# Mixer start and tile loop: PSUM banks of the first projections, the semaphore for the first value columns, and the order of the PE work

A Trainium2 kernel in raw Bass, reviewed for correctness before it was run.

## The reference

~~~python
import jax, jax.numpy as jnp
from jax import lax
import numpy as np
D_MODEL = 1024
BATCH = 1
SEQ = 512
DEPTH = 1
HEAD_DIM = 64
N_HEADS_SB = 8
N_HEADS_FOX = 8
D_SB = N_HEADS_SB * HEAD_DIM
D_FOX = N_HEADS_FOX * HEAD_DIM
D_MIX = D_SB + D_FOX
D_IN = 3 * D_SB + 3 * D_FOX + N_HEADS_FOX
D_FF = 2816
D_PLE = 256
BLOCK_Q = 128
EPS = 1e-6
FFN_RES_WEIGHT = 0.5
FORGET_BIAS_INIT = 3.0
kernel_name = "hybrid_stickbreak_fox_macaron_block"
def rms_norm(x, g):
    xf = x.astype(jnp.float32)
    y = xf * lax.rsqrt(jnp.mean(xf * xf, axis=-1, keepdims=True) + EPS)
    return (y * g.astype(jnp.float32)).astype(x.dtype)
def swiglu(h, w_gate, w_up, w_down):
    return (jax.nn.silu(h @ w_gate) * (h @ w_up)) @ w_down
def split_heads(t, n_heads):
    b, s, _ = t.shape
    return t.reshape(b, s, n_heads, HEAD_DIM).transpose(0, 2, 1, 3)
def merge_heads(t):
    b, h, s, d = t.shape
    return t.transpose(0, 2, 1, 3).reshape(b, s, h * d)
def stick_breaking_block(q_blk, k_pre, v_pre, q_start):
    n_q = q_blk.shape[2]
    n_k = k_pre.shape[2]
    z = jnp.einsum('bhqd,bhkd->bhqk', q_blk.astype(jnp.float32), k_pre.astype(jnp.float32)) * (HEAD_DIM ** -0.5)
    t_idx = q_start + jnp.arange(n_q)[:, None]
    s_idx = jnp.arange(n_k)[None, :]
    causal = s_idx < t_idx
    log_1m_beta = jnp.where(causal, jax.nn.log_sigmoid(-z), 0.0)
    tail = lax.cumsum(log_1m_beta, axis=3, reverse=True) - log_1m_beta
    a = jnp.where(causal, jnp.exp(jax.nn.log_sigmoid(z) + tail), 0.0)
    return jnp.einsum('bhqk,bhkd->bhqd', a, v_pre.astype(jnp.float32))
def forgetting_block(q_blk, k_pre, v_pre, fcum_q, fcum_k, q_start):
    n_q = q_blk.shape[2]
    n_k = k_pre.shape[2]
    logits = jnp.einsum('bhqd,bhkd->bhqk', q_blk.astype(jnp.float32), k_pre.astype(jnp.float32)) * (HEAD_DIM ** -0.5)
    logits = logits + fcum_q[..., :, None] - fcum_k[..., None, :]
    t_idx = q_start + jnp.arange(n_q)[:, None]
    s_idx = jnp.arange(n_k)[None, :]
    logits = jnp.where(s_idx <= t_idx, logits, -jnp.inf)
    w = jax.nn.softmax(logits, axis=-1)
    return jnp.einsum('bhqk,bhkd->bhqd', w, v_pre.astype(jnp.float32))
def token_mixer(h, w_in, b_forget, sb_group_g, fox_group_g, w_out):
    b, s, _ = h.shape
    proj = h @ w_in
    o = np.cumsum([0, D_SB, D_SB, D_SB, D_FOX, D_FOX, D_FOX, N_HEADS_FOX])
    q_sb = split_heads(proj[..., o[0]:o[1]], N_HEADS_SB)
    k_sb = split_heads(proj[..., o[1]:o[2]], N_HEADS_SB)
    v_sb = split_heads(proj[..., o[2]:o[3]], N_HEADS_SB)
    q_fx = split_heads(proj[..., o[3]:o[4]], N_HEADS_FOX)
    k_fx = split_heads(proj[..., o[4]:o[5]], N_HEADS_FOX)
    v_fx = split_heads(proj[..., o[5]:o[6]], N_HEADS_FOX)
    f_logit = proj[..., o[6]:o[7]].astype(jnp.float32) + b_forget.astype(jnp.float32)
    fcum = lax.cumsum(jax.nn.log_sigmoid(f_logit), axis=1).transpose(0, 2, 1)
    outs_sb, outs_fx = [], []
    for i in range(s // BLOCK_Q):
        s0 = i * BLOCK_Q
        s1 = s0 + BLOCK_Q
        outs_sb.append(stick_breaking_block(q_sb[:, :, s0:s1], k_sb[:, :, :s1], v_sb[:, :, :s1], s0))
        outs_fx.append(forgetting_block(q_fx[:, :, s0:s1], k_fx[:, :, :s1], v_fx[:, :, :s1],
                                        fcum[:, :, s0:s1], fcum[:, :, :s1], s0))
    o_sb = merge_heads(jnp.concatenate(outs_sb, axis=2))
    o_fx = merge_heads(jnp.concatenate(outs_fx, axis=2))
    merged = jnp.concatenate([rms_norm(o_sb, sb_group_g), rms_norm(o_fx, fox_group_g)], axis=-1)
    return merged.astype(h.dtype) @ w_out
def setup_inputs(seed: int = 0) -> dict:
    key = jax.random.key(seed)
    ks = iter(jax.random.split(key, 32))
    def dense(shape, fan_in):
        return jax.random.normal(next(ks), (DEPTH,) + shape, jnp.float32) * (fan_in ** -0.5)
    def gain(dim):
        return 1.0 + 0.02 * jax.random.normal(next(ks), (DEPTH, dim), jnp.float32)
    inp = {}
    inp["x"] = jax.random.normal(next(ks), (BATCH, SEQ, D_MODEL), jnp.float32)
    inp["p"] = jax.random.normal(next(ks), (DEPTH, BATCH, SEQ, D_PLE), jnp.float32)
    inp["ffn1_pre_g"] = gain(D_MODEL)
    inp["ffn1_w_gate"] = dense((D_MODEL, D_FF), D_MODEL)
    inp["ffn1_w_up"] = dense((D_MODEL, D_FF), D_MODEL)
    inp["ffn1_w_down"] = dense((D_FF, D_MODEL), D_FF)
    inp["ffn1_post_g"] = gain(D_MODEL)
    inp["mix_pre_g"] = gain(D_MODEL)
    inp["w_in"] = dense((D_MODEL, D_IN), D_MODEL)
    inp["b_forget"] = FORGET_BIAS_INIT + 0.5 * jax.random.normal(next(ks), (DEPTH, N_HEADS_FOX), jnp.float32)
    inp["sb_group_g"] = gain(D_SB)
    inp["fox_group_g"] = gain(D_FOX)
    inp["w_out"] = dense((D_MIX, D_MODEL), D_MIX)
    inp["mix_post_g"] = gain(D_MODEL)
    inp["ffn2_pre_g"] = gain(D_MODEL)
    inp["ffn2_w_gate"] = dense((D_MODEL, D_FF), D_MODEL)
    inp["ffn2_w_up"] = dense((D_MODEL, D_FF), D_MODEL)
    inp["ffn2_w_down"] = dense((D_FF, D_MODEL), D_FF)
    inp["ffn2_post_g"] = gain(D_MODEL)
    inp["ple_pre_g"] = gain(D_MODEL)
    inp["w_ple_gate"] = dense((D_MODEL, D_MODEL), D_MODEL)
    inp["w_ple_proj"] = dense((D_PLE, D_MODEL), D_PLE)
    inp["ple_post_g"] = gain(D_MODEL)
    return inp
def reference(x, p, ffn1_pre_g, ffn1_w_gate, ffn1_w_up, ffn1_w_down, ffn1_post_g,
              mix_pre_g, w_in, b_forget, sb_group_g, fox_group_g, w_out, mix_post_g,
              ffn2_pre_g, ffn2_w_gate, ffn2_w_up, ffn2_w_down, ffn2_post_g,
              ple_pre_g, w_ple_gate, w_ple_proj, ple_post_g):
    for i in range(DEPTH):
        f1 = swiglu(rms_norm(x, ffn1_pre_g[i]), ffn1_w_gate[i], ffn1_w_up[i], ffn1_w_down[i])
        x = x + FFN_RES_WEIGHT * rms_norm(f1, ffn1_post_g[i])
        m = token_mixer(rms_norm(x, mix_pre_g[i]), w_in[i], b_forget[i],
                        sb_group_g[i], fox_group_g[i], w_out[i])
        x = x + rms_norm(m, mix_post_g[i])
        f2 = swiglu(rms_norm(x, ffn2_pre_g[i]), ffn2_w_gate[i], ffn2_w_up[i], ffn2_w_down[i])
        x = x + FFN_RES_WEIGHT * rms_norm(f2, ffn2_post_g[i])
        gate = jax.nn.sigmoid(rms_norm(x, ple_pre_g[i]) @ w_ple_gate[i])
        e = gate * (p[i] @ w_ple_proj[i])
        x = x + rms_norm(e, ple_post_g[i])
    return x
_drawn_inputs = setup_inputs
def setup_inputs(seed=0):
    import zlib
    import numpy as np
    out = dict(_drawn_inputs(seed))
    spreads = {}
    factors = {'ffn1_pre_g': 3.938,
     'ffn1_post_g': 5.565,
     'mix_pre_g': 3.333,
     'sb_group_g': 23.919,
     'fox_group_g': 24.442,
     'mix_post_g': 12.32,
     'ffn2_pre_g': 24.019,
     'ffn2_post_g': 37.685,
     'ple_pre_g': 33.9,
     'ple_post_g': 24.111}
    for name, (base, spread) in spreads.items():
        noise = np.random.default_rng([zlib.crc32(name.encode()), seed]).standard_normal(out[name].shape)
        drawn = base * np.exp(spread * noise) if base else spread * noise
        out[name] = __import__('jax').numpy.asarray(drawn.astype(out[name].dtype))
    for name, factor in factors.items():
        out[name] = (out[name] * factor).astype(out[name].dtype)
    return out
~~~

## The kernel before

This version passed the check below.

Parts that the change does not touch are left out, as marked.

~~~python
import concourse.bass as bass
from concourse import mybir
from contextlib import ExitStack
P = 128
SEQ = 512
D = 1024
DC = D // P
FF = 2816
FC = FF // P
HEADS = 8
HD = 64
TILES = HEADS // 2
D_PLE = 256
TB = SEQ // P
EPS = 1e-6
MASKED = -1e30
GAINS = [("ffn1_pre_g", 8), ("ffn1_post_g", 8), ("mix_pre_g", 8), ("sb_group_g", 4), ("fox_group_g", 4),
         ("mix_post_g", 8), ("ffn2_pre_g", 8), ("ffn2_post_g", 8), ("ple_pre_g", 8)]
GAIN_AT = {}
GAIN_ROWS = 0
for _name, _rows in GAINS:
    GAIN_AT[_name] = GAIN_ROWS
    GAIN_ROWS += _rows
SLOTS = 4
STEP_UNITS = 8
STEPS = FC // 2
UP_UNITS = STEPS * STEP_UNITS
DOWN_UNITS = 2 * FC
TILE_UNITS = 12
PARTS = DC
PAIR_UNITS = 3
OUT_UNITS = PARTS + PAIR_UNITS * (DC // 2)
EARLY = 6
XIN_BANK = [4, 5, 6, 7] * 2
TAIL_STEPS = 2
BODY_STEPS = STEPS - TAIL_STEPS
TAIL_UNITS = 4 * TAIL_STEPS
PLE_UNITS = 20
U_UP = [0, UP_UNITS + DOWN_UNITS + TILES * TILE_UNITS + OUT_UNITS]
U_DOWN = [u + UP_UNITS for u in U_UP]
U_MIX = U_DOWN[0] + DOWN_UNITS
U_OUT = U_MIX + TILES * TILE_UNITS
U_PAIR = U_OUT + PARTS
PAIR_ORDER = [(0, 0), (1, 0), (0, 1), (0, 2), (1, 1), (1, 2), (2, 0), (2, 1), (2, 2), (3, 0), (3, 1), (3, 2)]
UNITS = U_DOWN[1] + DOWN_UNITS
MIX_PAIRS = [(3, 4), (2, 5), (0, 1)]
MIX_FIRST = [(2, 0), (2, 1), (2, 2), (3, 0), (3, 1), (3, 2), (0, 2), (0, 1), (1, 2), (0, 0), (1, 0), (1, 1)]
MIX_BANK = [0, 1, 7, 5, 6, 4]
Z_AT = {0: (0, 0, 512), 1: (1, 0, 384), 3: (1, 384, 128), 2: (2, 0, 256)}
Z_BANKS = [[0], [1, 3], [2]]
Z_W = [512, 512, 256]
Z_COLS = sum(Z_W)
PART_BANKS = [[(4,), (7, 4), (4,)], [(7,), (4, 0), (1,)]]
PART_AT = [[(0,), (1, 2), (3,)], [(4,), (5, 6), (7,)]]
PART_ROW = [2, 3, 4, 5, 6, 7, 0, 1]
EVICTED = PARTS - 2
T_PART = [2, 5]
BANK4_FREE = {2: 1, 3: 3, 5: 4}
L_AT = {3: (0, 0, 512), 2: (1, 0, 384), 0: (1, 384, 128), 1: (2, 0, 256)}
PROJ_BANK = [5, 6, 7, 4] * 2
GATE_BANK = [5, 6, 7, 4] * 2
XT_BANK = [1, 2, 3, 0] * 2
LAST_COLS = [slice(0, 256), slice(256, 512)]
LAST_BANK = 5
HALVES = [slice(0, 256), slice(256, 512)]
N_FFN1_PRE, N_FFN1_POST, N_MIX_PRE, N_SB, N_FOX, N_MIX_POST, N_FFN2_PRE, N_FFN2_POST, N_PLE_PRE = range(9)
SQ_AT = [0, 8, 17, 25, 29, 33, 42, 50, 59, 67]
ADD_AT = [0, 7, 12, 19, 23, 27, 32, 39, 44, 51]
SUM_AT = [0, 1, 3, 4, 5, 6, 8, 9, 11, 12]
HALVED = [N_FFN1_POST, N_MIX_POST, N_FFN2_POST]
ORDER = [range(8), [4, 5, 6, 7, 0, 1, 2, 3], range(8), range(8)]
FIRST_THREE = [(0, 0), (0, 1), (1, 0)]
SECOND_AHEAD = [(), (), (0,), (1, 2), (3,), (4,), (5, 6), (7,)]
# ... lines 74 to 77 left out
def build(nc, t, out):
    f32, f32r = mybir.dt.float32, mybir.dt.float32r
    ALU, ACT, AX = mybir.AluOpType, mybir.ActivationFunctionType, mybir.AxisListType.X
    MUL, ADD, SUB, MAX, MIN = ALU.mult, ALU.add, ALU.subtract, ALU.max, ALU.min
    def ds(start, size):
        return bass.ds(start, size)
    with ExitStack() as ctx:
        def sb(name, shape, dt=f32):
            return ctx.enter_context(nc.sbuf_tensor(name, shape, dt))
        def sem(name):
            return ctx.enter_context(nc.semaphore(name))
# ... lines 89 to 109 left out
        H = [big[:, 0:FC, :], big[:, FC:2 * FC, :]]
# ... lines 111 to 146 left out
        bank = [ctx.enter_context(nc.psum_tensor(f"bank{i}", [P, SEQ], f32)) for i in range(8)]
        Z, O_BANK, G_BANK, L_BANKS, T_BANK = bank[0:3], bank[3], bank[4], [bank[5], bank[6]], bank[7]
        PT_BANKS = [L_BANKS[1], L_BANKS[0], T_BANK]
        gains_loaded, b_loaded, wf_loaded, p_loaded = map(sem, ("gains_loaded", "b_loaded", "wf_loaded", "p_loaded"))
        first_gains_loaded = sem("first_gains_loaded")
        x_loaded = [sem(f"x_loaded{i}") for i in range(4)]
        raw_loaded = [sem(f"raw_loaded{i}") for i in range(SLOTS)]
        raw_loaded_2nd = [sem(f"raw_loaded_2nd{i}") for i in range(SLOTS)]
        w_hi, w_lo, w_used = sem("w_hi"), sem("w_lo"), sem("w_used")
        zeroed, consts, const_hi = sem("zeroed"), sem("consts"), sem("const_hi")
        gains_t, gains_ready, x_t = sem("gains_t"), sem("gains_ready"), sem("x_t")
        x_ready, xg_hi, xg_lo = sem("x_ready"), sem("xg_hi"), sem("xg_lo")
        squared, acc_zero, added, summed, ln_done, rms_ready = map(sem, (
            "squared", "acc_zero", "added", "summed", "ln_done", "rms_ready"))
        gate_out, up_out, silu_done, h_f, h_hi_s, h_lo_s = map(sem, (
            "gate_out", "up_out", "silu_done", "h_full", "h_hi", "h_lo"))
        y_done, y_copied, y_scaled = sem("y_done"), sem("y_copied"), sem("y_scaled")
        pad_zero = sem("pad_zero")
        wf_zero, wf_hi, wf_lo, f_done, f_step, f_act, f4_ready = map(sem, (
            "wf_zero", "wf_hi", "wf_lo", "f_done", "f_step", "f_act", "f4_ready"))
        f_half, last_two = sem("f_half"), sem("last_two")
        hold_ready, qk_hi, qk_lo, v_t, v_hi, v_lo = map(sem, (
            "hold_ready", "qk_hi", "qk_lo", "v_t", "v_hi", "v_lo"))
        z_done, absz, exp_z, lnz, sp_full, sp_hi, sp_lo, tri_done, a_exp, a_hi, a_lo = map(sem, (
            "z_done", "absz", "exp_z", "lnz", "sp_full", "sp_hi", "sp_lo", "tri_done", "a_exp", "a_hi", "a_lo"))
        l_done, neg_max, p_exp, rcp, p_scaled, pt_done, pt_hi, pt_lo = map(sem, (
            "l_done", "neg_max", "p_exp", "rcp", "p_scaled", "pt_done", "pt_hi", "pt_lo"))
        o_done, o_added, o_hi, o_out = sem("o_done"), sem("o_added"), sem("o_hi"), sem("o_out")
        o_half, k_doubled = sem("o_half"), sem("k_doubled")
        fx_doubled = [sem(f"fx_doubled{hh}") for hh in range(2)]
        part_hi, part_lo = sem("part_hi"), sem("part_lo")
        fox_done, y_half, y_out = sem("fox_done"), sem("y_half"), sem("y_out")
        p_t, p_copied, p_hi, p_lo = sem("p_t"), sem("p_copied"), sem("p_hi"), sem("p_lo")
        ple_loaded = [sem(f"ple_loaded{i}") for i in range(2)]
        ple_hi, ple_lo, g_post_loaded = sem("ple_hi"), sem("ple_lo"), sem("g_post_loaded")
        post_part = sem("post_part")
# ... lines 183 to 190 left out
        def _(sp):
# ... lines 192 to 201 left out
            w_in = t["w_in"][0].rearrange("(k p) n -> p k n", p=P)
            def load_unit(u, slot, src, k, size=4 * P):
                if not isinstance(u, int) or u >= SLOTS:
                    sp.wait_ge(w_lo, u - SLOTS + 1)
                dst = w_raw[:, slot, 0:size].rearrange("p (k n) -> p k n", k=k)
                sp.dma_start(dst, src).then_inc(raw_loaded[slot], 16)
            def load_up(f):
                w = [t[f"ffn{f + 1}_w_{kind}"][0].rearrange("(k p) n -> p k n", p=P) for kind in ("gate", "up")]
# ... lines 210 to 239 left out
            w_pp = t["w_ple_proj"][0].rearrange("(k p) n -> p k n", p=P)
            def load_ple(i, slot, src):
                if not isinstance(i, int) or i >= 2:
                    sp.wait_ge(ple_lo, i - 1)
                sp.dma_start(ple_raw[slot].unsqueeze(1), src).then_inc(ple_loaded[slot], 16)
            def load_gates(step):
                for i in range(2):
# ... lines 247 to 280 left out
            for j, (kp, cp) in enumerate(MIX_FIRST):
# ... lines 282 to 284 left out
                for k, loaded in enumerate((raw_loaded, raw_loaded_2nd)):
                    sp.dma_start(w_raw[:, u % SLOTS, 256 * k:256 * k + 256].rearrange("p (c n) -> p c n", c=2),
                                 w_six[:, 2 * kp + k, c0:c1 + 1:c1 - c0, 0:P]).then_inc(loaded[u % SLOTS], 16)
            def double_k(tile):
                for hh in range(2):
                    sp.wait_ge(qk_hi, 8 * tile + 2 * hh + 2)
                    sp.dma_start(plain(k_twice[hh][others[hh], :]), plain(k_twice[hh][halves[hh], :])).then_inc(k_doubled, 16)
            def double_fx(tile):
                if tile == 0:
                    sp.wait_ge(pad_zero, 10)
                    sp.wait_ge(f_act, 6)
                for hh in range(2):
                    hd = 2 * tile + hh
                    sp.wait_ge(qk_hi, 8 * tile + 2 * hh + 6)
                    first = HD * (1 - hh)
                    sp.dma_start(plain(kf_twice[hh][others[hh], :]), plain(kf_twice[hh][halves[hh], :])).then_inc(fx_doubled[hh], 16)
                    sp.dma_start(plain(q_aug[hh][halves[hh], :]), plain(qf_both[hh][halves[hh], :])).then_inc(fx_doubled[hh], 16)
                    sp.dma_start(plain(q_aug[hh][first:first + 2, :]), plain(f4[hd:hd + 33:32, :])).then_inc(fx_doubled[hh], 16)
                    sp.dma_start(plain(k_aug[hh][first + 32:first + 34, :]),
                                 plain(f4[64 + hd:64 + hd + 33:32, :])).then_inc(fx_doubled[hh], 16)
# ... lines 305 to 380 left out
        CONSTS, IDENT = 9, 5
        def gate_bank(r, c):
            return bank[LAST_BANK if c.start else GATE_BANK[r]]
        def w_slot(p, slot, first, size=P):
            return w_r[:, p, slot, first:first + size]
        def v_source(kind):
            return (T_BANK, O_BANK)[kind][:, :].rearrange("p (s h d) -> p s h d", s=TB, h=2)
        @block.scalar
        def _(act):
# ... lines 390 to 399 left out
            def ahead(base, i, stride, j):
# ... lines 401 to 405 left out
                else:
                    split_hi(16 * ((base + j) // SLOTS + 2) + i * (4 * stride), slot, after=base + j + 1 + stride * i)
            def squares(n, k, src, c=slice(0, SEQ)):
                if k >= 2:
                    act.wait_ge(added, ADD_AT[n] + max(1, k - 2))
                act.activation(sq[:, k % 2, c], src, ACT.Square).then_inc(squared, 1)
            def factor(n, slot, s_bank, count, half=0, c=slice(0, SEQ)):
                act.wait_ge(summed, SUM_AT[n] + half + 1)
                act.activation(rms[:, slot, c], s_bank[:, c], ACT.Ln, bias=eps_col[:, :], scale=1.0 / count).then_inc(ln_done, 1)
                act.wait_ge(ln_done, SUM_AT[n] + half + 1)
                act.activation(rms[:, slot, c], rms[:, slot, c], ACT.Exp, scale=-0.5).then_inc(rms_ready, 1)
            def factor_halves(n, banks):
                for h, c in enumerate(HALVES):
                    factor(n, 0, banks[h], D, h, c)
            def prep(stage, n, gain, used, between=None):
# ... lines 421 to 423 left out
                for i, k in enumerate(ORDER[stage]):
                    for h, c in enumerate(HALVES if i == 0 else (slice(0, SEQ),)):
                        act.wait_ge(x_ready, 9 * stage + h if i == 0 else x_at(stage, i))
                        act.activation(xg[:, 0, k, c], xT[:, k, c], ACT.Copy, scale=gains[:, g + k:g + k + 1]).then_inc(xg_hi, 1)
                    squares(n, i, xT[:, k, :])
                    if between:
                        between(i)
            def up(f, pre_bank):
                n = N_FFN1_PRE if f == 0 else N_FFN2_PRE
                def step(s, first=False, p_copy=False):
                    for j in range(EARLY if first else 0, STEP_UNITS):
                        ahead(U_UP[f], s, STEP_UNITS, j)
# ... lines 436 to 511 left out
                    if m == 7:
                        act.wait_ge(w_used, base + 8)
                        for h, c in enumerate(HALVES):
                            squares(n, 7, bank[3][:, c], c)
                    else:
                        act.wait_ge(y_done, 6 * f + m)
                        squares(n, m, bank[m - 4][:, :])
                ahead(base, 0, 4, 7)
                if f == 1:
                    act.wait_ge(w_lo, UNITS)
                    e_copy(0)
                    e_copy(1)
                factor_halves(n, (bank[4], bank[7]))
            def qk_split(tile, kind):
                first = isinstance(tile, int) and tile == 0
                act.wait_ge(hold_ready, (2, 4)[kind] if first else 6 * tile + 3 * kind + 2)
                q, k, cq = ((q_both, k_twice, 0), (qf_both, kf_twice, 3))[kind]
                for hh in range(2):
                    act.activation(q[hh][halves[hh], :], hold[halves[hh], cq, :], ACT.Copy).then_inc(qk_hi, 1)
                    act.activation(k[hh][halves[hh], :], hold[halves[hh], cq + 1, :], ACT.Copy).then_inc(qk_hi, 1)
            def v_split(tile, kind):
                act.wait_ge(v_t, 2 * tile + kind + 1)
                act.activation(v_r[kind][:, :, :, 0, :], v_source(kind), ACT.Copy).then_inc(v_hi, 1)
            def softplus(hd):
                for b in range(3):
                    e = el[:, 512 * b:512 * b + Z_W[b]]
                    act.wait_ge(z_done, 3 * hd + b + 1)
                    act.activation(e, Z[b][:, 0:Z_W[b]], ACT.Abs).then_inc(absz, 1)
                    act.wait_ge(absz, 3 * hd + b + 1)
                    act.activation(e, e, ACT.Exp, scale=-1.0).then_inc(exp_z, 1)
                    act.wait_ge(exp_z, 3 * hd + b + 1)
                    act.activation(e, e, ACT.Ln, bias=1.0).then_inc(lnz, 1)
# ... lines 544 to 547 left out
            def mixer_start():
# ... lines 549 to 561 left out
                act.wait_ge(f_act, 1)
                act.activation(fa, fa, ACT.Exp, scale=-1.0).then_inc(f_act, 1)
                act.wait_ge(f_act, 2)
                act.activation(fa, fa, ACT.Ln, bias=1.0).then_inc(f_act, 1)
# ... lines 566 to 569 left out
                act.wait_ge(f_act, 4)
                act.activation(f4[64:64 + HEADS, :], plain(f4[0:HEADS, :]), ACT.Copy, scale=-1.0).then_inc(f_act, 1)
                act.wait_ge(f_step, 5)
                act.activation(f4[96:96 + HEADS, :], plain(f4[32:32 + HEADS, :]), ACT.Copy, scale=-1.0).then_inc(f_act, 1)
                softplus(0)
                ahead(U_MIX, 0, TILE_UNITS, 10)
                ahead(U_MIX, 0, TILE_UNITS, 11)
            def mixer_tile(j, more):
                for hh in range(2):
# ... lines 579 to 624 left out
                    def out_hi(kind, gain):
                        if hh == 0:
                            return
                        act.wait_ge(o_added, 2 * hd + kind + 2)
                        g = gains[:, ds(GAIN_AT[gain] + j, 1)]
                        act.activation(oT[0][:, ds(j + 4 * kind, 1), :], o_sum[:, kind, :].unsqueeze(1), ACT.Copy,
                                       scale=g).then_inc(o_hi, 1)
                        act.wait_ge(added, ADD_AT[N_SB] + 2 * j + kind)
                        act.activation(o_sq, o_sum[:, kind, :], ACT.Square).then_inc(squared, 1)
# ... lines 634 to 661 left out
            def first_hi(k):
                g = GAIN_AT["ffn1_pre_g"]
                act.wait_ge(x_t, k + 1)
                act.activation(xg[:, 0, k, :], bank[XIN_BANK[k]][:, :], ACT.Copy, scale=gains[:, g + k:g + k + 1]).then_inc(xg_hi, 1)
            def first_x(k):
                act.wait_ge(xg_lo, k + 1)
# ... lines 668 to 733 left out
            for b in range(TB):
                last = b == TB - 1
                def sigmoid(r, c=slice(0, SEQ), done=0):
# ... lines 737 to 739 left out
                    act.activation(sig[r % 4][:, c], gate_bank(r, c)[:, c], ACT.Sigmoid,
                                   scale=cols[:, 0, b:b + 1]).then_inc(sig_done, 1)
                def square(r):
                    half = r % 2
# ... lines 744 to 759 left out
                act.wait_ge(post_sum, b + 1)
                act.activation(cols[:, 3, b:b + 1], cols[:, 3, b:b + 1], ACT.Ln, bias=eps_col[:, :], scale=1.0 / D).then_inc(post_ln, 1)
                act.wait_ge(post_ln, b + 1)
                act.activation(cols[:, 3, b:b + 1], cols[:, 3, b:b + 1], ACT.Exp, scale=-0.5).then_inc(post_ready, 1)
        @block.vector
        def _(dve):
# ... lines 766 to 795 left out
            def low(stage, i, gain):
                g = GAIN_AT[gain]
                k = ORDER[stage][i]
                for h, c in enumerate(HALVES if i == 0 else (slice(0, SEQ),)):
                    dve.wait_ge(xg_hi, 9 * stage + h if i == 0 else x_at(stage, i))
                    dve.scalar_tensor_tensor(xg[:, 1, k, c], xT[:, k, c], gains[:, g + k:g + k + 1],
                                             plain(xg[:, 0, k, c]), MUL, SUB).then_inc(xg_lo, 1)
            def into_x(stage, n, gain, source, pre_gain, between=None):
                g = GAIN_AT[gain]
# ... lines 805 to 831 left out
            def up(f):
                n = N_FFN1_PRE if f == 0 else N_FFN2_PRE
                def step(s, st, units=range(0, STEP_UNITS), first=False):
                    for j in units:
                        ahead(U_UP[f], s, STEP_UNITS, j)
# ... lines 837 to 845 left out
                    for a in range(2):
                        dve.tensor_tensor(gu[a], banks[a][:, :], rms[:, 0, :], MUL).then_inc(gate_out, 1)
                    for a in range(2):
                        dve.tensor_tensor(gu[2 + a], banks[2 + a][:, :], rms[:, 0, :], MUL).then_inc(up_out, 1)
                    for a in range(2):
                        at = 2 * s + (2 * STEPS * f + a + 1)
                        dve.wait_ge(silu_done, at)
                        dve.wait_ge(up_out, at)
                        dve.tensor_tensor(gu[2 + a], gu[a], gu[2 + a], MUL).then_inc(h_f, 1)
                    for a in range(2):
                        at = 2 * s + (2 * STEPS * f + a + 1)
# ... lines 857 to 893 left out
                    ahead(base, 0, 4, j)
                for m in range(4):
                    add(n, m)
                    if m == 0:
                        dve.wait_ge(squared, SQ_AT[n] + 1)
                    dve.tensor_copy(y_low[:, m, :], bank[m + 4][:, :]).then_inc(y_copied, 1)
                for j in range(4, 7):
                    ahead(base, 0, 4, j)
                if f == 1:
                    for i in range(2):
                        ple_lo_row(PLE_UNITS - 2 + i, i)
                for m in range(4, 6):
                    add(n, m)
                add_last_two(n)
                ahead(base, 0, 4, 7)
            def hold_tile_column(c, src):
                scale = HD ** -0.5 if c in (0, 3) else 1.0
                dve.scalar_tensor_tensor(hold[:, c, :], src, scale, rms[:, 0, :], MUL, MUL).then_inc(hold_ready, 1)
            def qk_split(tile, kind):
                q, k, low, cq = ((q_both, k_twice, k_low, 0), (qf_both, kf_twice, k_aug, 3))[kind]
                for hh in range(2):
                    dve.wait_ge(qk_hi, 8 * tile + (4 * kind + 2 * hh + 1))
                    dve.tensor_tensor(q[hh][others[hh], :], hold[halves[hh], cq, :], plain(q[hh][halves[hh], :]),
                                      SUB).then_inc(qk_lo, 1)
                    dve.wait_ge(qk_hi, 8 * tile + (4 * kind + 2 * hh + 2))
                    dve.tensor_tensor(low[hh][halves[hh], :], hold[halves[hh], cq + 1, :], plain(k[hh][halves[hh], :]),
                                      SUB).then_inc(qk_lo, 1)
            def v_split(tile, kind):
                dve.wait_ge(v_hi, 2 * tile + kind + 1)
                dve.tensor_tensor(v_r[kind][:, :, :, 1, :], v_source(kind), plain(v_r[kind][:, :, :, 0, :]),
                                  SUB).then_inc(v_lo, 1)
            def softplus(hd, b):
                c = slice(512 * b, 512 * b + Z_W[b])
# ... lines 927 to 931 left out
                    dve.wait_ge(sp_hi, 3 * hd + b + 1)
                    dve.tensor_tensor(sp_r[1][:, c], spf[:, c], plain(sp_r[0][:, c]), SUB).then_inc(sp_lo, 1)
            def mixer_start():
                for j in range(EARLY, 9):
                    ahead(U_MIX, 0, TILE_UNITS, j)
                    if j == EARLY:
                        dve.wait_ge(wf_hi, 1)
                        dve.tensor_tensor(wf_part[1], wf_raw, plain(wf_part[0]), SUB).then_inc(wf_lo, 1)
                dve.memset(scan_ones, 1.0).then_inc(f_step, 1)
                dve.wait_ge(rms_ready, SUM_AT[N_MIX_PRE] + 1)
                dve.memset(acc[:, 0, :], 0.0).then_inc(acc_zero, 1)
                dve.memset(acc[:, 1, :], 0.0).then_inc(acc_zero, 1)
                def hold_pair(cp):
                    dve.wait_ge(w_used, U_MIX + MIX_FIRST.index((ORDER[1][-1] // 2, cp)) + 1)
                    for c in MIX_PAIRS[cp]:
                        hold_tile_column(c, bank[MIX_BANK[c]][:, :])
                hold_pair(2)
                dve.wait_ge(f_done, 1)
                dve.tensor_copy(fl, bank[3][32:32 + HEADS, :]).then_inc(f_half, 1)
                dve.wait_ge(f_half, 1)
                dve.tensor_tensor(fz, bank[3][0:HEADS, :], fl, ADD).then_inc(f_half, 1)
                dve.wait_ge(f_half, 2)
                dve.tensor_tensor(fz, fz, rms[0:HEADS, 0, :], MUL).then_inc(f4_ready, 1)
                qk_split(0, 0)
                hold_pair(0)
                dve.wait_ge(f4_ready, 1)
                dve.wait_ge(f_act, 3)
                dve.tensor_scalar(fz, fz, b_col[:, :], 0.0, ADD, MIN).then_inc(f_step, 1)
                dve.wait_ge(f_step, 2)
                dve.tensor_tensor(fz, fz, fa, SUB).then_inc(f_step, 1)
                dve.wait_ge(f_step, 3)
                dve.tensor_tensor_scan(fl, scan_ones, fz, 0.0, MUL, ADD).then_inc(f_step, 1)
                ahead(U_MIX, 0, TILE_UNITS, 9)
                dve.wait_ge(f_act, 4)
# ... lines 966 to 974 left out
            def mixer_tile(j, more):
                for hh in range(2):
# ... lines 977 to 987 left out
                    def project_out(g):
                        if more:
                            dve.wait_ge(w_used, U_MIX + TILE_UNITS + 6 * hh + 2 * g + 2 + TILE_UNITS * j)
                            hold_tile_column(3 * hh + g, G_BANK[:, :])
                    def softmax_max(b):
# ... lines 993 to 1000 left out
                    def normalise(i, b):
# ... lines 1002 to 1005 left out
                        dve.wait_ge(rcp, 4 * hd + i + 1)
                        dve.tensor_scalar(pr[:, c], pr[:, c], stat[:, 2, b:b + 1], None, MUL).then_inc(p_scaled, 1)
                    if hh == 0:
                        v_split(j, 0)
# ... lines 1010 to 1034 left out
                    def out_sum(kind):
                        dve.wait_ge(o_half, 2 * hd + kind + 1)
                        dve.tensor_tensor(o_sum[halves[hh], kind, :], O_BANK[halves[1], :], o_sum[halves[hh], kind, :],
                                          ADD).then_inc(o_added, 1)
                    def out_lo(kind, gain):
                        if hh == 0:
                            return
                        dve.wait_ge(o_hi, 2 * j + kind + 1)
                        dve.scalar_tensor_tensor(oT[1][:, ds(j + 4 * kind, 1), :].squeeze(1), o_sum[:, kind, :],
                                                 gains[:, ds(GAIN_AT[gain] + j, 1)],
                                                 plain(oT[0][:, ds(j + 4 * kind, 1), :].squeeze(1)), MUL, SUB).then_inc(o_out, 1)
                        add_out(j, kind)
                    out_sum(0)
# ... lines 1048 to 1075 left out
            dve.wait_ge(gains_t, 1)
            dve.tensor_copy(gains[:, 0:first], bank[7][:, 0:first]).then_inc(gains_ready, 1)
            def first_lo(k):
                g = GAIN_AT["ffn1_pre_g"]
                dve.wait_ge(xg_hi, k + 1)
                dve.scalar_tensor_tensor(xg[:, 1, k, :], bank[XIN_BANK[k]][:, :], gains[:, g + k:g + k + 1],
                                         plain(xg[:, 0, k, :]), MUL, SUB).then_inc(xg_lo, 1)
            lo_of(1, 0)
            first_lo(0)
# ... lines 1085 to 1099 left out
            dve.wait_ge(gains_t, 2)
            dve.tensor_copy(gains[:, first:GAIN_ROWS], bank[4][:, first:GAIN_ROWS]).then_inc(gains_ready, 1)
            dve.wait_ge(gains_ready, 2)
            for name in ("ffn1_post_g", "ffn2_post_g"):
                post = gains[:, GAIN_AT[name]:GAIN_AT[name] + DC]
                dve.tensor_scalar(post, post, 0.5, None, MUL).then_inc(gains_ready, 1)
            up(0)
            down(0)
# ... lines 1108 to 1202 left out
        def _(pe):
# ... lines 1204 to 1371 left out
            def mixer_start():
                started = set()
                pe.wait_ge(y_copied, 4)
                def mix(j, kk):
                    kp, cp = MIX_FIRST[j]
                    k = 2 * kp + kk
# ... lines 1378 to 1382 left out
                        return
                    pe.wait_ge(xg_lo, x_at(1, i))
                    for cc in range(2):
                        c = MIX_PAIRS[cp][cc]
                        if c not in started:
                            started.add(c)
                            if MIX_BANK[c] in (4, 7):
                                pe.wait_ge(ln_done, SUM_AT[N_FFN1_POST] + 2)
                            if MIX_BANK[c] < 4:
                                pe.wait_ge(x_ready, x_at(1, MIX_BANK[c]))
                        last = blocks(bank[MIX_BANK[c]][:, :], (U_MIX + j) % SLOTS, 256 * kk + P * cc,
                                      xg[:, 0, k, :], xg[:, 1, k, :], i == 0, i == DC - 1)
                    if kk == 1:
                        last.then_inc(w_used, 1)
                for kk in range(2):
                    mix(0, kk)
                    mix(1, kk)
                for j in range(2, TILE_UNITS):
                    mix(j, 0)
                    mix(j, 1)
                    if j == 7:
                        sum_rows(N_MIX_PRE, bank[2])
                    if j == 8:
                        pe.wait_ge(xg_lo, x_at(1, DC - 1))
                        pe.wait_ge(wf_lo, 1)
                        for k in range(DC):
                            for part in range(2):
                                last = pe.matmul(bank[3][:, :], wf_cols[:, k, :], xg[:, part, k, :], start=k == 0 and part == 0,
                                                 stop=k == DC - 1 and part == 1, skip_group_check=True)
                        last.then_inc(f_done, 1)
                first_scores(0, 0)
                pe.wait_ge(f4_ready, 1)
            def first_scores(tile, hh):
                pe.wait_ge(k_doubled, 32 * tile + 32)
                pe.wait_ge(qk_lo, 8 * tile + 2 + 2 * hh)
                pe.wait_ge(a_exp, 6 * tile + 3 * hh + 1)
                for b in range(3):
                    for c in Z_BANKS[b]:
# ... lines 1421 to 1426 left out
                    last.then_inc(z_done, 1)
            def v_transpose(kind):
                c, b = ((2, T_BANK), (5, O_BANK))[kind]
                for s in range(TB):
                    last = pe.transpose(b[:, s * P:(s + 1) * P], hold[:, c, s * P:(s + 1) * P], ident[:, :])
                last.then_inc(v_t, 1)
            def mixer_tile(j, more):
                for hh in range(2):
                    hd = 2 * j + hh
                    def project(g, halves=(0, 1)):
                        if not more:
                            return
                        for kh in halves:
                            x = 6 * hh + 2 * g + kh
                            pe.wait_ge(w_lo, U_MIX + TILE_UNITS + x + 1 + TILE_UNITS * j)
                            if kh == 0:
                                pe.wait_ge(hold_ready, 6 + 3 * hh + g + 6 * j)
                            for kk in range(4):
                                k = 4 * kh + kk
                                last = blocks(G_BANK[:, :], x % SLOTS, P * kk, xg[:, 0, k, :], xg[:, 1, k, :],
                                              k == 0, k == DC - 1)
                            last.then_inc(w_used, 1)
                    def parts(x):
                        if more:
                            return
                        for r, b in zip(PART_AT[hh][x], PART_BANKS[hh][x]):
                            pe.wait_ge(w_lo, U_OUT + r + 1)
                            if b == 7:
                                pe.wait_ge(v_lo, 2 * TILES)
                            if b == 0:
                                pe.wait_ge(a_exp, 3 * hd + 2)
                            if r == 0:
                                pe.wait_ge(hold_ready, 6 * TILES)
                                pe.wait_ge(o_out, 2 * TILES - 3)
                            if r in BANK4_FREE:
                                pe.wait_ge(part_lo, BANK4_FREE[r])
                            for k in range(TILES - 1):
                                last = blocks(bank[b][:, :], (U_OUT + r) % SLOTS, P * k, oT[0][:, k, :], oT[1][:, k, :],
                                              k == 0, k == TILES - 2)
                            last.then_inc(w_used, 1)
                    def logits(b):
                        lb, at, w = L_AT[b]
                        lbank = L_BANKS[lb % 2]
                        dst = lbank[:, at:at + w]
                        pe.matmul(dst, qf_both[hh][:, b * P:(b + 1) * P], kf_twice[hh][:, 0:w], start=at == 0, stop=False,
                                  skip_group_check=True)
                        pe.matmul(dst, q_aug[hh][:, b * P:(b + 1) * P], k_aug[hh][:, 0:w], start=False, stop=False,
                                  skip_group_check=True)
                        return pe.matmul(lbank[:, at + b * P:at + (b + 1) * P], ident_r, mask_fx, start=False, stop=True,
                                         skip_group_check=True)
                    def first_logits():
                        pe.wait_ge(qk_lo, 8 * j + 6 + 2 * hh)
                        pe.wait_ge(fx_doubled[hh], 64 * j + 64)
                        logits(3).then_inc(l_done, 1)
                        logits(2)
                        logits(0).then_inc(l_done, 1)
                    def transposes():
                        if hh == 0:
                            pe.wait_ge(hold_ready, 6 * j + 6)
                            pe.wait_ge(o_added, 2 * hd + 1)
                            v_transpose(0)
                            v_transpose(1)
                    if not more:
                        first_logits()
                        transposes()
                    project(0)
                    parts(0)
                    if more:
                        first_logits()
                        transposes()
                    pe.wait_ge(sp_lo, 3 * hd + 3)
                    for c in range(TB):
                        b, at, w = Z_AT[c]
                        for jc in range(c, TB):
                            jb, jat, jw = Z_AT[jc]
                            off = at + (jc - c) * P
                            lhs = tri_r if jc == c else full_r
                            for part in range(2):
                                last = pe.matmul(Z[b][:, off:off + jw], lhs, sp_r[part][:, 512 * jb + jat:512 * jb + jat + jw],
                                                 start=False, stop=(jc == TB - 1 and part == 1), skip_group_check=True)
                    last.then_inc(tri_done, 1)
                    pe.wait_ge(p_exp, 4 * hd + 1)
                    logits(1).then_inc(l_done, 1)
                    project(1)
                    parts(1)
# ... lines 1512 to 1520 left out
                    pe.wait_ge(a_lo, 3 * hd + 3)
                    pe.wait_ge(o_added, 2 * hd + 1)
                    if hh == 0:
                        pe.wait_ge(v_lo, 2 * j + 2)
# ... lines 1525 to 1542 left out
                    pe.wait_ge(pt_lo, 3 * hd + 3)
                    pe.wait_ge(o_added, 2 * hd + 2)
                    weigh(1, pt_r)
                    if hh == 1 and more:
# ... lines 1547 to 1563 left out
            def first_halves(i):
                banks = bank[4 * (i % 2):4 * (i % 2) + 4]
                u = pair_unit(i, 0)
                if i == 0:
                    pe.wait_ge(o_out, 2 * TILES - 1)
                if i >= 2:
                    pe.wait_ge(y_out, 2 * i - 2)
# ... lines 1571 to 1580 left out
            def second_halves(i):
                banks = bank[4 * (i % 2):4 * (i % 2) + 4]
                if i == 0:
                    pe.wait_ge(o_out, 2 * TILES)
                if i == 1:
                    pe.wait_ge(ln_done, SUM_AT[N_FOX] + 1)
# ... lines 1587 to 1653 left out
NAMES = ["x", "p", "ffn1_pre_g", "ffn1_w_gate", "ffn1_w_up", "ffn1_w_down", "ffn1_post_g", "mix_pre_g", "w_in",
         "b_forget", "sb_group_g", "fox_group_g", "w_out", "mix_post_g", "ffn2_pre_g", "ffn2_w_gate", "ffn2_w_up",
         "ffn2_w_down", "ffn2_post_g", "ple_pre_g", "w_ple_gate", "w_ple_proj", "ple_post_g"]
def kernel(**inputs):
# ... lines 1658 to 1662 left out
    for name in NAMES:
        arrays[f"in_{name}"] = np.ascontiguousarray(inputs[name])
        tensors[name] = nc.dram_tensor(f"in_{name}", arrays[f"in_{name}"].shape, mybir.dt.float32, kind="ExternalInput").ap()
    out = nc.dram_tensor("out_x", (1, SEQ, D), mybir.dt.float32, kind="ExternalOutput").ap()
# ... lines 1667 to 1670 left out
~~~

## The change

The change lets the PE start the next tile's first projection without waiting for the first tile's value columns to be evacuated. Column 3 now accumulates in bank 4, which `project` reuses as `G_BANK`, and column 5 moves to bank 5. The first value columns 2 and 5 report on a new semaphore `first_v`, so every `hold_ready` target after the start drops by two. The PE also interleaves the first three mix units instead of two, and the value transposes get one common place after `project(0)`, `parts(0)` and `first_logits`.

~~~diff
--- before.py
+++ after.py
@@ -44,9 +44,9 @@
 PAIR_ORDER = [(0, 0), (1, 0), (0, 1), (0, 2), (1, 1), (1, 2), (2, 0), (2, 1), (2, 2), (3, 0), (3, 1), (3, 2)]
 UNITS = U_DOWN[1] + DOWN_UNITS
 MIX_PAIRS = [(3, 4), (2, 5), (0, 1)]
 MIX_FIRST = [(2, 0), (2, 1), (2, 2), (3, 0), (3, 1), (3, 2), (0, 2), (0, 1), (1, 2), (0, 0), (1, 0), (1, 1)]
-MIX_BANK = [0, 1, 7, 5, 6, 4]
+MIX_BANK = [0, 1, 7, 4, 6, 5]
 Z_AT = {0: (0, 0, 512), 1: (1, 0, 384), 3: (1, 384, 128), 2: (2, 0, 256)}
 Z_BANKS = [[0], [1, 3], [2]]
 Z_W = [512, 512, 256]
 Z_COLS = sum(Z_W)
@@ -163,8 +163,9 @@
         y_done, y_copied, y_scaled = sem("y_done"), sem("y_copied"), sem("y_scaled")
         pad_zero = sem("pad_zero")
         wf_zero, wf_hi, wf_lo, f_done, f_step, f_act, f4_ready = map(sem, (
             "wf_zero", "wf_hi", "wf_lo", "f_done", "f_step", "f_act", "f4_ready"))
+        first_v = sem("first_v")
         f_half, last_two = sem("f_half"), sem("last_two")
         hold_ready, qk_hi, qk_lo, v_t, v_hi, v_lo = map(sem, (
             "hold_ready", "qk_hi", "qk_lo", "v_t", "v_hi", "v_lo"))
         z_done, absz, exp_z, lnz, sp_full, sp_hi, sp_lo, tri_done, a_exp, a_hi, a_lo = map(sem, (
@@ -523,9 +524,9 @@
                     e_copy(1)
                 factor_halves(n, (bank[4], bank[7]))
             def qk_split(tile, kind):
                 first = isinstance(tile, int) and tile == 0
-                act.wait_ge(hold_ready, (2, 4)[kind] if first else 6 * tile + 3 * kind + 2)
+                act.wait_ge(hold_ready, (2, 4)[kind] if first else 6 * tile + 3 * kind)
                 q, k, cq = ((q_both, k_twice, 0), (qf_both, kf_twice, 3))[kind]
                 for hh in range(2):
                     act.activation(q[hh][halves[hh], :], hold[halves[hh], cq, :], ACT.Copy).then_inc(qk_hi, 1)
                     act.activation(k[hh][halves[hh], :], hold[halves[hh], cq + 1, :], ACT.Copy).then_inc(qk_hi, 1)
@@ -905,11 +906,11 @@
                 for m in range(4, 6):
                     add(n, m)
                 add_last_two(n)
                 ahead(base, 0, 4, 7)
-            def hold_tile_column(c, src):
+            def hold_tile_column(c, src, held=hold_ready):
                 scale = HD ** -0.5 if c in (0, 3) else 1.0
-                dve.scalar_tensor_tensor(hold[:, c, :], src, scale, rms[:, 0, :], MUL, MUL).then_inc(hold_ready, 1)
+                dve.scalar_tensor_tensor(hold[:, c, :], src, scale, rms[:, 0, :], MUL, MUL).then_inc(held, 1)
             def qk_split(tile, kind):
                 q, k, low, cq = ((q_both, k_twice, k_low, 0), (qf_both, kf_twice, k_aug, 3))[kind]
                 for hh in range(2):
                     dve.wait_ge(qk_hi, 8 * tile + (4 * kind + 2 * hh + 1))
@@ -943,9 +944,9 @@
                 dve.memset(acc[:, 1, :], 0.0).then_inc(acc_zero, 1)
                 def hold_pair(cp):
                     dve.wait_ge(w_used, U_MIX + MIX_FIRST.index((ORDER[1][-1] // 2, cp)) + 1)
                     for c in MIX_PAIRS[cp]:
-                        hold_tile_column(c, bank[MIX_BANK[c]][:, :])
+                        hold_tile_column(c, bank[MIX_BANK[c]][:, :], first_v if c in (2, 5) else hold_ready)
                 hold_pair(2)
                 dve.wait_ge(f_done, 1)
                 dve.tensor_copy(fl, bank[3][32:32 + HEADS, :]).then_inc(f_half, 1)
                 dve.wait_ge(f_half, 1)
@@ -1394,11 +1395,11 @@
                                       xg[:, 0, k, :], xg[:, 1, k, :], i == 0, i == DC - 1)
                     if kk == 1:
                         last.then_inc(w_used, 1)
                 for kk in range(2):
-                    mix(0, kk)
-                    mix(1, kk)
-                for j in range(2, TILE_UNITS):
+                    for j in range(3):
+                        mix(j, kk)
+                for j in range(3, TILE_UNITS):
                     mix(j, 0)
                     mix(j, 1)
                     if j == 7:
                         sum_rows(N_MIX_PRE, bank[2])
@@ -1439,9 +1440,9 @@
                         for kh in halves:
                             x = 6 * hh + 2 * g + kh
                             pe.wait_ge(w_lo, U_MIX + TILE_UNITS + x + 1 + TILE_UNITS * j)
                             if kh == 0:
-                                pe.wait_ge(hold_ready, 6 + 3 * hh + g + 6 * j)
+                                pe.wait_ge(hold_ready, 4 + 3 * hh + g + 6 * j)
                             for kk in range(4):
                                 k = 4 * kh + kk
                                 last = blocks(G_BANK[:, :], x % SLOTS, P * kk, xg[:, 0, k, :], xg[:, 1, k, :],
                                               k == 0, k == DC - 1)
@@ -1455,9 +1456,9 @@
                                 pe.wait_ge(v_lo, 2 * TILES)
                             if b == 0:
                                 pe.wait_ge(a_exp, 3 * hd + 2)
                             if r == 0:
-                                pe.wait_ge(hold_ready, 6 * TILES)
+                                pe.wait_ge(hold_ready, 6 * TILES - 2)
                                 pe.wait_ge(o_out, 2 * TILES - 3)
                             if r in BANK4_FREE:
                                 pe.wait_ge(part_lo, BANK4_FREE[r])
                             for k in range(TILES - 1):
@@ -1474,27 +1475,25 @@
                                   skip_group_check=True)
                         return pe.matmul(lbank[:, at + b * P:at + (b + 1) * P], ident_r, mask_fx, start=False, stop=True,
                                          skip_group_check=True)
                     def first_logits():
+                        pe.wait_ge(first_v, 2)
                         pe.wait_ge(qk_lo, 8 * j + 6 + 2 * hh)
                         pe.wait_ge(fx_doubled[hh], 64 * j + 64)
                         logits(3).then_inc(l_done, 1)
                         logits(2)
                         logits(0).then_inc(l_done, 1)
-                    def transposes():
-                        if hh == 0:
-                            pe.wait_ge(hold_ready, 6 * j + 6)
-                            pe.wait_ge(o_added, 2 * hd + 1)
-                            v_transpose(0)
-                            v_transpose(1)
                     if not more:
                         first_logits()
-                        transposes()
                     project(0)
                     parts(0)
                     if more:
                         first_logits()
-                        transposes()
+                    if hh == 0:
+                        pe.wait_ge(hold_ready, 6 * j + 4)
+                        pe.wait_ge(o_added, 2 * hd + 1)
+                        v_transpose(0)
+                        v_transpose(1)
                     pe.wait_ge(sp_lo, 3 * hd + 3)
                     for c in range(TB):
                         b, at, w = Z_AT[c]
                         for jc in range(c, TB):
~~~

## The check

The check is the build for the chip, then a run in the instruction-level simulator with its race detector on. The run must end, and the outputs must be finite and agree with the reference within bounds. The ways it can end:

A. it passes
B. a data race: two accesses to the same memory (SBUF, PSUM or DRAM) that nothing orders, a PSUM bank conflict among them
C. a semaphore race: a wait that different increments can meet, or an increment or clear that is not ordered with a wait and can change what the wait sees
D. deadlock or hang: instructions wait on each other for ever, whether the build finds the cycle, the simulator stops, or the run times out
E. NaN or inf turns up in an output or on the way
F. wrong values: finite, but they differ from the reference by more than the check allows
G. a read of memory that was never written or still holds another tile's data, or an access out of bounds
H. the build refuses the kernel: no space, an operand or instruction that the hardware rules do not allow, or a check of the builder such as low-precision accumulation
I. the chip stops the program with an error

## The review, before the run

**`hold_ready` counts.** Only `hold_tile_column` on the DVE raises it.
- The start used to give 6. It now gives 4 (columns 0, 1, 3, 4), plus `first_v` = 2.
- Each of the three `more` tiles adds 6, so the total is 22.
- ACT `qk_split` for tile t ≥ 1 needs columns 0 and 1 at 4+6(t-1)+2 = 6t, and columns 3 and 4 at 6t+3. That matches `6 * tile + 3 * kind`. The first tile keeps (2, 4), and columns 3 and 4 are still the third and fourth increments.
- `project` waits `4 + 3 * hh + g + 6 * j`: 4 for the first, 5 after column 0 is read, 9 for the last, then 10 for tile 1. Each value means the previous contents of bank 4 have been read.
- `parts` waits 6·4-2 = 22, the exact total. The transposes wait 6j+4, which is every column of tile j for j ≥ 1.

**First value columns.** For j = 0 the transposes' wait of 4 does not cover columns 2 and 5. `first_logits` executes `pe.wait_ge(first_v, 2)` earlier in PE program order on both the `more` and the last-tile path. That wait covers `hold[:, 2]`, `hold[:, 5]`, bank 7 (reused as `T_BANK`) and bank 5 (reused by `logits(3)`). Later trips find it already met.

**PSUM banks.** The Trainium skill's PSUM page says two engines on one bank and quadrant raise an error, so each overlap matters.
- `hold_pair(0)` reads banks 4 and 6 after unit 10, while the PE runs unit 11 in banks 7 and 5.
- `hold_pair(1)` reads 7 and 5 while the PE may run `first_scores` (0–2) or `project(0)` (4). These are disjoint.
- Column 3 in bank 4 gets `pe.wait_ge(ln_done, SUM_AT[N_FFN1_POST] + 2)` because 4 is in (4, 7), unless it is started in the early-return branch in `mix`, which is code not shown.
- Column 5 in bank 5 relies on `y_copied` ≥ 4, exactly as column 3 did there.

**New mix order.** `mix(2, 0)` now comes before any k=5 work.
- Bank 1 still holds y for k=5, so `pe.wait_ge(x_ready, x_at(1, MIX_BANK[c]))` now does real work. It waits for `x_at(1, 1)`, when `into_x` has read bank 1.
- This adds no cycle, because `mix(0, 1)` needs `xg_lo` at `x_at(1, 1)`, which already implies that `x_ready`.
- Unit 2's weights are split before the stage, since `ahead(base, 0, 4, 7)` in `down` reaches unit U_MIX+3.
- `w_used` still rises for units 0, 1, 2 in order, and each bank accumulates k in the same order.

**Last tile: the place that deserves the least trust.** `parts(0)` now precedes the transposes, so its waits must not depend on `v_t`.
- `w_lo` at U_OUT+1 has the index that `project(0)` would use with x=0. In the `more` tiles that wait already stood before the transposes. The DVE `ahead` calls of the start through 9 cover units 12 and 13. Tile 2 runs the same body, so U_OUT+0 should be split before DVE `v_split(3, 0)`.
- `o_out` ≥ 5 is tile 2's kind 0, produced in the hh=1 pass of the previous body.
- `hold_ready` 22 is also complete by then.
- r=0 has no `BANK4_FREE` wait and uses bank 4, while the transposes use 7 and 3. There is no cycle and no bank conflict.

**Earlier `project(0)` in tile 0.** It touches bank 4, ready weight slots and `xg`. The DVE overwrites `hold[:, 0]` only after its own `qk_split`, which waited on ACT's `qk_hi`. Later transposes of columns 2 and 5 precede the `project` whose `w_used` permits overwriting them.

**Remaining checks.** `first_v` has one producer and is never cleared, so no other increment can meet its wait. One more semaphore stays below the 256 on the core, of which some are reserved. Shapes, dtypes and arithmetic are unchanged. The residual doubt is code not shown: the early-return branch in `mix`, or an old `hold_ready` target left there.

A 82%, B 6%, C 2%, D 6%, E 0.5%, F 2%, G 0.5%, H 0.5%, I 0.5%

Forecast: A

## The result

The version passed the check. It also gave the right result on a Trainium2 chip.

## An earlier try

An earlier version of this change failed with a data race:

~~~text
PsumBankConflict: PSUM bank conflict (core 0): PE WRITE(bank5) and the earlier DVE READ(bank5) both use PSUM bank 5, partitions 0-31, and nothing orders them: the earlier instruction is DVE instruction #323 and engine PE is only synchronized with DVE instructions through #319. Two engines may not access one 2048-byte PSUM bank within the same 32-partition quadrant at the same time, reads included and whether or not their bytes overlap (here partitions 0-127 on DVE and 0-127 on PE): the bank is one single-ported RAM per partition and the hardware does not arbitrate. On trn2 the NEFF runs to completion and NRT reports TRAINIUM_NC_ERROR_TYPE_PSUM_COLLISION (NRT_EXEC_COMPLETED_WITH_ERR, code 1004), a colliding read can return corrupted data and a colliding Activation or DVE write is mostly dropped; measured for every pairing of a PE write, an Activation read or write and a DVE read or write in one block, clean across quadrants and across banks. Order the two with a semaphore wait, or put them on different banks. (neuron-cc's scheduler fences such pairs, in a pass concourse does not run; Tile serializes the accesses to each PSUM bank.)
[cut]
~~~

From that version to this one:

~~~diff
--- before.py
+++ after.py
@@ -1470,32 +1470,32 @@
                         lbank = L_BANKS[lb % 2]
                         dst = lbank[:, at:at + w]
                         pe.matmul(dst, qf_both[hh][:, b * P:(b + 1) * P], kf_twice[hh][:, 0:w], start=at == 0, stop=False,
                                   skip_group_check=True)
                         pe.matmul(dst, q_aug[hh][:, b * P:(b + 1) * P], k_aug[hh][:, 0:w], start=False, stop=False,
                                   skip_group_check=True)
                         return pe.matmul(lbank[:, at + b * P:at + (b + 1) * P], ident_r, mask_fx, start=False, stop=True,
                                          skip_group_check=True)
                     def first_logits():
+                        pe.wait_ge(first_v, 2)
                         pe.wait_ge(qk_lo, 8 * j + 6 + 2 * hh)
                         pe.wait_ge(fx_doubled[hh], 64 * j + 64)
                         logits(3).then_inc(l_done, 1)
                         logits(2)
                         logits(0).then_inc(l_done, 1)
                     if not more:
                         first_logits()
                     project(0)
                     parts(0)
                     if more:
                         first_logits()
                     if hh == 0:
                         pe.wait_ge(hold_ready, 6 * j + 4)
-                        pe.wait_ge(first_v, 2)
                         pe.wait_ge(o_added, 2 * hd + 1)
                         v_transpose(0)
                         v_transpose(1)
                     pe.wait_ge(sp_lo, 3 * hd + 3)
                     for c in range(TB):
                         b, at, w = Z_AT[c]
                         for jc in range(c, TB):
                             jb, jat, jw = Z_AT[jc]
                             off = at + (jc - c) * P
~~~

## Which parts matter

Each of these was run through the same check:

- the change without its part at lines 1459 to 1478 (from `pe.wait_ge(hold_ready, 6 * TILES)`) of the kernel before: failed with a data race ("PsumBankConflict: PSUM bank conflict (core 0): PE WRITE(bank5) and the earlier DVE READ(bank5) both use PSUM bank 5, partitions 0-31, and nothing orders them: the earlier instruction is DVE instruction #323 and engine PE is only synchronized with DVE instructions through #319. Two engines may not access one 2048-byte PSUM bank within the same 32-partition quadrant at the same time, reads included and whether or not their bytes overlap (here partitions 0-127 on DVE and 0-127 on PE): the bank is one single-ported RAM per partition and the hardware does not")
- the change without its part at lines 1483 to 1496 (from `def transposes():`) of the kernel before: deadlocked ("DeadlockException: Deadlock detected! / simulate(): machine quiescent with 7 timeline(s) still parked — deadlock: /   core 0 I-1140: parked on SemWait { wait: SyncWait { sync_type: semaphore, id: 158, ant_name: Some("v_t"), wait_mode: sem_ge_reg, wait_value: None, wait_reg: Some("Activation_tmp_1137") }, receive_overhead_ns: 8 }")

## Why

The version passed the check and gave the right result on a Trainium2 chip. The riskiest places hold for these reasons.

**Bank 5 at the first logits.** `MIX_BANK` now puts column 5 in bank 5, and `hold_tile_column(5, ...)` reads it on the DVE in `hold_pair(1)`. `L_AT[3]` selects `L_BANKS[0]`, which is also bank 5, so `logits(3)` writes it on the PE.

Before the change, `project(0)` in tile 0 waited for `hold_ready` 6, which covered the read of column 5, then in bank 4. The new target is 4 and covers only columns 0, 1, 3 and 4. The cover now comes from `pe.wait_ge(first_v, 2)` at the top of `first_logits`.

Two runs decide this. The earlier try had the same wait just before the transposes, after `first_logits`, and failed with "PE WRITE(bank5) and the earlier DVE READ(bank5)". Leaving out lines 1459 to 1478, which removes the wait, gave the same message. The wait on `qk_lo` is therefore no substitute: the PE was synchronized only through DVE #319, and the read was #323.

**The transposes.** For j = 0, columns 2 and 5 of `hold` and bank 7 (`T_BANK`) are covered by the same `first_v` wait, earlier in PE order. For j ≥ 1, `6 * j + 4` counts every column of tile j.

The run with the old `transposes` kept its target `6 * j + 6` and deadlocked. In PE order, the wait for `hold_ready` 6 in tile 0 stands after `project(0)` and before `project(1)`. The start gives 4, and `project(0)` can lead to at most a fifth increment. The sixth comes from the DVE's `project_out(1)`, which waits for the `w_used` of `project(1)`. So the PE waits for the DVE, and the DVE for a PE instruction behind that wait. The printed ACT wait on `v_t` fits this: `v_t` is raised by the transposes that the PE never reached. The PE's own parked wait is not printed, so this is read from the code.

**The other `hold_ready` targets.** The total is 4 + 3·6 = 22.
- `parts` waits for `6 * TILES - 2` = 22. The old 24 could never be met. That value was in place in the run without lines 1459 to 1478, but the race was reported first, so its hang is not shown.
- The old ACT target in `qk_split` would be 23 for tile 3, kind 1, which is also above 22 (not run).
- The old `project` target of 6 in tile 0 would wait for increments that follow from `project` itself (not run).

**Bank 4.** `project(0)` writes `G_BANK`, which is bank 4. Column 3 now sits there and is counted by `hold_ready` 4. Had column 5 stayed in bank 4, the target of 4 would not have covered its read, and the PE write could have met it (not run).

**Bank 1 in the interleaved start.** `mix(2, 0)` now comes before any work on k = 5, and bank 1 still holds y for k = 5. In the printed code the unchanged line `pe.wait_ge(x_ready, x_at(1, MIX_BANK[c]))` orders it; the condition of the early return above it lies in lines left out. Without that line, nothing printed would keep the PE in the new order from overwriting y before it was read (not run).

**Overwriting `hold`.** Column 2 is replaced only after `project(2)`, and column 5 only in the hh = 1 pass. Both stand after the transposes in PE order.

The evidence does not settle the bank swap, the mix order, or the `qk_split` and `project` targets one by one. The placement of `hold_pair(1)` on the DVE lies in lines left out.

## On a chip

The chip run is shown to give the right result, so nothing about the values of that run is left open. One right result does not by itself prove the order of accesses: the Trainium skill's page "PSUM — Partial Sum Buffer" says the hardware does not arbitrate colliding accesses to a bank, so the ordering claim rests on the race detector and the waits in the code. Nothing shown tells what the earlier try did on a chip.

## The review in hindsight

The review was right, and the deciding step was this: "`first_logits` executes `pe.wait_ge(first_v, 2)` earlier in PE program order on both the `more` and the last-tile path." It went on to name "bank 5 (reused by `logits(3)`)", which is exactly the conflict that the earlier try and one of the left-out runs met. Its total of 22 for `hold_ready` and its check of the transposes' target also stand; the other left-out run shows that the old target `6 * j + 6` deadlocks.

One flaw is the ranking. The review called the last tile's move of `parts(0)` ahead of the transposes the place that deserves the least trust. The runs put the danger in tile 0. There `project(0)` no longer waits for the value columns, so the later PE writes to their banks need another cover. The review closed that place in a few lines and did not say how narrow the margin was: the same wait a few lines lower in PE order leaves `logits(3)` uncovered.

It also listed the new targets without working out what an old one would do. With `6 * j + 6`, four increments from the start and at most one from `project(0)` make five against six, which shows the deadlock on paper.

## What to carry to other kernels

When a wait is weakened so that work can start earlier, list every later access on that engine that the old, stronger value was covering. On every path, put the replacement wait before the first of them that the new value does not cover. Here the same wait a few lines lower left a bank conflict.

When increments move to a new semaphore, recompute every target of the old one. Check each against the increments that can arrive before the waiting engine's next step, since one stale target deadlocked.
